# A change to a kernel

A Trainium2 kernel in Tile. Each change is traced through the code before it is run; then its result is given, and at the end why.

## The inputs

From the reference program:

~~~python
D_MODEL = 1024
BATCH = 1
SEQ = 512
DEPTH = 2
HEAD_DIM = 64
H_FOX = 8
H_SB = 8
N_HEADS = H_FOX + H_SB
MIX_WIDTH = N_HEADS * HEAD_DIM
ATTN_IN = 3 * MIX_WIDTH + H_FOX
CONV_WIDTH = D_MODEL
CONV_K = 3
FFN_CONV_K = 3
D_FF = 2816
Q_BLOCK = 128
N_ATTN = (DEPTH + 1) // 2
N_CONV = DEPTH // 2
EPS = 1e-6
kernel_name = 'fox_stickbreak_shortconv_hybrid'
_drawn_inputs = setup_inputs
def setup_inputs(seed: int = 0) -> dict:
    key = jax.random.key(seed)
    ks = jax.random.split(key, 20)
    f32 = jnp.float32
    out_scale = (2 * DEPTH) ** -0.5
    def normal(k, shape, scale):
        return scale * jax.random.normal(k, shape, f32)
    def gain(k, shape):
        return 1.0 + 0.05 * jax.random.normal(k, shape, f32)
    x = jax.random.normal(ks[0], (BATCH, SEQ, D_MODEL), f32)
    attn_norm = gain(ks[1], (N_ATTN, D_MODEL))
    attn_w_in = normal(ks[2], (N_ATTN, D_MODEL, ATTN_IN), D_MODEL ** -0.5)
    attn_f_bias = jnp.linspace(1.0, 6.0, H_FOX, dtype=f32)[None, :] + normal(ks[3], (N_ATTN, H_FOX), 0.1)
    fox_q_gain = gain(ks[4], (N_ATTN, HEAD_DIM))
    fox_k_gain = gain(ks[5], (N_ATTN, HEAD_DIM))
    sb_q_gain = gain(ks[6], (N_ATTN, HEAD_DIM))
    sb_k_gain = gain(ks[7], (N_ATTN, HEAD_DIM))
    attn_w_out = normal(ks[8], (N_ATTN, MIX_WIDTH, D_MODEL), out_scale * MIX_WIDTH ** -0.5)
    conv_norm = gain(ks[9], (N_CONV, D_MODEL))
    conv_w_in = normal(ks[10], (N_CONV, D_MODEL, 3 * CONV_WIDTH), D_MODEL ** -0.5)
    conv_kernel = normal(ks[11], (N_CONV, CONV_K, CONV_WIDTH), CONV_K ** -0.5)
    conv_w_out = normal(ks[12], (N_CONV, CONV_WIDTH, D_MODEL), out_scale * CONV_WIDTH ** -0.5)
    ffn_norm = gain(ks[13], (DEPTH, D_MODEL))
    ffn_w_up = normal(ks[14], (DEPTH, D_MODEL, 2 * D_FF), D_MODEL ** -0.5)
    ffn_conv = normal(ks[15], (DEPTH, FFN_CONV_K, 2 * D_FF), FFN_CONV_K ** -0.5)
    ffn_w_down = normal(ks[16], (DEPTH, D_FF, D_MODEL), out_scale * D_FF ** -0.5)
    return {
        'x': x,
        'attn_norm': attn_norm, 'attn_w_in': attn_w_in, 'attn_f_bias': attn_f_bias,
        'fox_q_gain': fox_q_gain, 'fox_k_gain': fox_k_gain,
        'sb_q_gain': sb_q_gain, 'sb_k_gain': sb_k_gain, 'attn_w_out': attn_w_out,
        'conv_norm': conv_norm, 'conv_w_in': conv_w_in, 'conv_kernel': conv_kernel,
        'conv_w_out': conv_w_out,
        'ffn_norm': ffn_norm, 'ffn_w_up': ffn_w_up, 'ffn_conv': ffn_conv, 'ffn_w_down': ffn_w_down,
    }
def setup_inputs(seed=0):
    import zlib
    import numpy as np
    out = dict(_drawn_inputs(seed))
    spreads = {}
    factors = {'attn_norm': 2.715,
     'fox_q_gain': 8.0,
     'fox_k_gain': 8.0,
     'sb_q_gain': 7.914,
     'sb_k_gain': 8.0,
     'ffn_norm': 2.938,
     'conv_norm': 3.864}
    for name, (base, spread) in spreads.items():
        noise = np.random.default_rng([zlib.crc32(name.encode()), seed]).standard_normal(out[name].shape)
        drawn = base * np.exp(spread * noise) if base else spread * noise
        out[name] = __import__('jax').numpy.asarray(drawn.astype(out[name].dtype))
    for name, factor in factors.items():
        out[name] = (out[name] * factor).astype(out[name].dtype)
    return out
~~~

## The kernel

This version passes the check below. Parts that the changes do not touch are left out, as marked.

~~~python
from contextlib import ExitStack
import concourse.bass as bass
import concourse.tile as tile
from concourse import mybir
from concourse._compat import with_exitstack
from concourse.masks import make_identity
F32 = mybir.dt.float32
F32R = mybir.dt.float32r
BF16 = mybir.dt.bfloat16
I32 = mybir.dt.int32
AF = mybir.ActivationFunctionType
ALU = mybir.AluOpType
AX = mybir.AxisListType
P = 128
S = 512
NB = S // P
D = 1024
ND = D // P
DFF = 2816
NF = DFF // P
HD = 64
EPS = 1e-6
MASKED = -1.0e30
CHUNK = 1056
# ... lines 25 to 31 stand in the diff
        self.turn, self.since = turn, 0.0
class Op:
    def __init__(self, engine, us, fn, rank, mode):
        self.engine, self.us, self.fn, self.rank, self.mode = engine, us, fn, rank, mode
        self.deps, self.slots, self.start, self.done = [], [], None, None
# ... lines 37 to 43 stand in the diff
        self.rings[name] = (size, [], strict)
    def op(self, engine, us, fn, r=(), w=(), rank=0.0, mode=None, ahead=()):
        o = Op(engine, us, fn, rank, mode or ("full" if engine == "PE" else None))
        o.ahead, o.index = list(ahead), len(self.ops)
        seen = set()
        for key in r:
            seen.update(self.wrote.get(key, ()))
        for key in w:
            seen.update(self.wrote.get(key, ()))
            seen.update(self.read.get(key, ()))
        for key in r:
            self.read.setdefault(key, []).append(o)
        for key in w:
            self.wrote[key], self.read[key] = [o], []
        o.deps = [d for d in self.ops if d in seen] if len(seen) > 8 else list(seen)
        for key in (*r, *w):
            slot = key if isinstance(key, Slot) else key[0] if isinstance(key, tuple) and isinstance(key[0], Slot) else None
            if slot is not None and slot not in o.slots:
                o.slots.append(slot)
                slot.ops.append(o)
        self.ops.append(o)
        return o
    def lands(self, o, on):
# ... lines 67 to 79 stand in the diff
    def order(self):
        left = {o: len(o.deps) for o in self.ops}
        users = {}
        for o in self.ops:
            for d in o.deps:
                users.setdefault(d, []).append(o)
        waiting = {}
        for o in self.ops:
            if not left[o]:
                waiting.setdefault(o.engine, []).append(o)
        free, mode, stream, table, out = {}, [None], [0.0], "sigmoid", []
        self.at = {}
        while any(waiting.values()):
            best = None
            for engine, ops in waiting.items():
# ... lines 95 to 106 stand in the diff
                        found.append((t, o))
# ... lines 108 to 117 stand in the diff
            t, o = best
            engine, us = o.engine, o.us
            if engine == "PE":
                if mode[0] not in (None, o.mode):
                    us += self.SWITCH
                mode[0] = o.mode
            if engine == "ACT" and o.mode not in (None, table):
                us += self.TABLE
                table = o.mode
            o.start = t
            free[engine] = t + us
            o.done = t + us + self.AFTER[engine]
            if engine == "SP":
                stream[0] = max(stream[0], t + 2.8) + us * 1.1
                free[engine] = t + 0.5
                o.done = stream[0] + 0.1
            for slot in (*o.slots, *o.ahead):
                if slot.number is None:
                    slot.since = self.room(slot)
                    slot.number = len(self.rings[slot.ring][1])
                    self.rings[slot.ring][1].append(slot)
            self.chunk = max(self.chunk, getattr(o, "chunk", 0))
            waiting[engine].remove(o)
            out.append(o)
            for u in users.get(o, ()):
                left[u] -= 1
                if not left[u]:
                    waiting.setdefault(u.engine, []).append(u)
        assert len(out) == len(self.ops), "operations left"
        return out
    def issue(self):
        for o in self.order():
            for slot in (*o.slots, *o.ahead):
                if slot.tile is None:
                    slot.tile = slot.make()
            o.fn()
@with_exitstack
def trunk(
    ctx: ExitStack,
    tc: tile.TileContext,
    x, attn_norm, attn_w_in, attn_f_bias, fox_q_gain, fox_k_gain, sb_q_gain, sb_k_gain,
    attn_w_out, conv_norm, conv_w_in, conv_kernel, conv_w_out, ffn_norm, ffn_w_up,
    ffn_conv, ffn_w_down, out,
):
    nc = tc.nc
    act, dve, pe, pool = nc.scalar, nc.vector, nc.tensor, nc.gpsimd
    const = ctx.enter_context(tc.tile_pool(name="const", bufs=1))
    wp = ctx.enter_context(tc.tile_pool(name="wp", bufs=3))
    work = ctx.enter_context(tc.tile_pool(name="work", bufs=2))
    tiny = ctx.enter_context(tc.tile_pool(name="tiny", bufs=4))
    n_ps, pools = [0], {}
    def bank(tag):
        n_ps[0] += 1
        ps = pools["ps"]
# ... lines 172 to 178 stand in the diff
    heads_in = const.tile([4, P], F32, tag="heads_in", name="heads_in")
    f_bias = const.tile([P, 8], F32, tag="f_bias", name="f_bias")
    for i, g in enumerate((fox_q_gain, fox_k_gain, sb_q_gain, sb_k_gain)):
        nc.gpsimd.dma_start(heads_in[i:i + 1, :].rearrange("o (j d) -> o j d", j=2), g[:, None, :].to_broadcast([1, 2, HD]))
    warm = tiny.tile([P, 1], F32, tag="warm", name="warm", bufs=1)
# ... lines 184 to 196 stand in the diff
        for e in range(2):
# ... lines 198 to 203 stand in the diff
    head_gains = const.tile([P, 4], F32, tag="head_gains", name="head_gains")
    def gain_of(norm, f):
        return gains[:, norm + f:norm + f + 1]
    def ffn_tap(layer, j, t):
        i = (layer * 3 + j) * 44 + t
        return taps[:, i:i + 1]
    def conv_tap(j, t):
        i = 24 + j * 8 + t
        return gains[:, i:i + 1]
    def behind(later, earlier):
        tc.add_manual_dep(
            later.ins, earlier.ins.name,
            mybir.DependencyInfo(mybir.DependencyClass.NoSync, mybir.DependencyReason.DATA), reason="order",
        )
    clock, later, fillers, quota = [0.0], [], [], [0.0]
    def spend(us):
        clock[0] += us
        while later and later[0][0] <= clock[0]:
            later.pop(0)[2]()
    def after(us, fn):
        later.append((clock[0] + us, len(later), fn))
        later.sort(key=lambda e: e[0])
    def flush():
        while later:
            later.pop(0)[2]()
    def fill(us):
        quota[0] += us
        while quota[0] > 0 and fillers:
            before = clock[0]
            if next(fillers[0], None) is None:
                fillers.pop(0)
            quota[0] -= clock[0] - before
# ... lines 236 to 238 left out
    wanted, ready, at, halve = [], [], [0], {}
    def want(dram, k0, nk, c0, n, *more):
        wanted.append((dram, k0, nk, (c0, n) + more))
    def load(i):
        dram, k0, nk, parts = wanted[i]
        n = sum(parts[1::2])
        raw = wp.tile([P, CHUNK], F32, tag="raw", name=f"raw{i}")
        hi = wp.tile([P, CHUNK], F32R, tag="whi", name=f"whi{i}", bufs=3)
        lo = wp.tile([P, CHUNK], F32R, tag="wlo", name=f"wlo{i}", bufs=3)
# ... lines 248 to 254 left out
        def part(a, b):
            at_ = slice(a * n, b * n)
            made = act.activation(hi[:, at_], raw[:, at_], AF.Copy)
            dve.tensor_tensor(lo[:, at_], raw[:, at_], f32(hi[:, at_]), op=ALU.subtract)
            return made
        halve[i] = part, nk
        return [t[:, 0:nk * n].rearrange("p (k c) -> p k c", c=n) for t in (hi, lo)]
    def split_all(i, last=None):
        part, nk = halve.pop(i)
        made = part(0, nk)
        if last is not None:
            behind(made, last)
    def weights(ahead=AHEAD):
        while len(ready) < min(len(wanted), at[0] + 1 + ahead):
            ready.append(load(len(ready)))
            split_all(len(ready) - 1)
        at[0] += 1
        return ready[at[0] - 1]
# ... lines 273 to 278 left out
    def mm3(acc, w, rhs, first, last):
        hi, lo = (turns(x) for x in rhs)
        pe.matmul(acc, w[0], hi, start=first, stop=False)
# ... lines 282 to 284 left out
    h = const.tile([P, ND, S], F32, tag="h", name="h")
    hs_hi = const.tile([P, ND, S], F32R, tag="hs_hi", name="hs_hi")
    hs_lo = const.tile([P, ND, S], F32R, tag="hs_lo", name="hs_lo")
    class Norm:
        def __init__(self, name, base, acc=True):
            self.name, self.base = name, base
            self.row, self.held = None, []
            self.acc = work.tile([P, S], F32, tag="y", name=f"nacc_{name}") if acc else None
        def feed(self, f, src):
            g = gain_of(self.base, f)
# ... lines 295 to 302 left out
        def scale_steps(self, sums):
            made = {}
            def mean():
                made["v"] = tiny.tile([P, NB], F32, tag="nv", name=f"nv_{self.name}")
                self.col = const.tile([P, NB], F32, tag="ncol", name=f"ncol_{self.name}", bufs=2)
                dve.tensor_scalar(made["v"], sums, 1.0 / D, EPS, op0=ALU.mult, op1=ALU.add)
            return [mean] + rsqrt(lambda: self.col, lambda: made["v"], NB, self.name)
        def scale(self, sums):
            for step in self.scale_steps(sums):
                step()
            after(NROWS, self.spread)
        def spread(self):
            self.row = rowp.tile([P, S], F32, tag="nrow", name=f"nrow_{self.name}")
            t = bank("c")
            for b in range(NB):
                pe.transpose(t[:, b * P:(b + 1) * P], self.col[:, b:b + 1].to_broadcast([P, P]), ident)
            act.activation(self.row, t, AF.Copy)
            for fn in self.held:
                fn()
        def scaled(self, fn):
            if self.row is None:
# ... lines 324 to 334 left out
    def rsqrt(dst, v, n, name):
        have = {}
        def t(tag, dt=F32):
            return tiny.tile([P, n], dt, tag=f"{tag}{n}", name=f"{tag}_{name}")
# ... lines 339 to 358 left out
        steps = [half, shifted, guess]
        for i in range(3):
            steps += [square, product, lambda i=i: better(i == 2)]
        return steps
# ... lines 363 to 384 left out
    for o in range(ND):
        for part in (2, 1, 0):
            want(conv_w_in[0], 0, 8, part * D + o * P, P)
# ... lines 388 to 399 left out
    def choose():
        one = const.tile([P, 4, 4], F32, tag="one", name="one")
        pool.memset(one, 0.0)
        for j in range(4):
            for e in range(2):
                pool.affine_select(
                    out=one[:, j, :], in_=one[:, j, :], pattern=[[-1, 4]], compare_op=ALU.not_equal,
                    fill=1.0, base=-(e * HD + 4 * j), channel_multiplier=1,
                )
        both = const.tile([P, 2, 4], F32, tag="both", name="both")
        pool.tensor_tensor(both, one[:, 0::2, :], one[:, 1::2, :], op=ALU.add)
        two = const.tile([P, 4, 2], F32, tag="two", name="two")
        pool.tensor_tensor(two, one[:, :, 0:2], one[:, :, 2:4], op=ALU.add)
        by = const.tile([P, 4], F32, tag="by", name="by")
        pool.tensor_tensor(by, two[:, :, 0], two[:, :, 1], op=ALU.add)
        cols = const.tile([P, 4], F32, tag="cols", name="cols")
# ... lines 416 to 418 left out
        sel = {n: cols[:, i:i + 1] for i, n in enumerate(("hi", "lo", "q", "-k"))}
# ... lines 420 to 422 left out
    gate = const.tile([P, NB, 8], F32, tag="gate", name="gate")
    def mm3_rhs(acc, lhs, w, first, last):
        pe.matmul(acc, lhs[0], w[0], start=first, stop=False)
        pe.matmul(acc, lhs[0], w[1], start=False, stop=False)
        pe.matmul(acc, lhs[1], w[0], start=False, stop=last)
    rx2 = const.tile([P, NB], F32, tag="rx2", name="rx2")
# ... lines 429 to 431 left out
    def load_small():
# ... lines 433 to 437 left out
        for layer in range(2):
            rows = ffn_conv[layer].rearrange("j (t p) -> (j t) p", p=P)
            for half in range(2):
                q.dma_start(taps_in()[:, 2 * layer + half, :], rows[66 * half:66 * (half + 1), :])
    plan = Plan()
    attn = ExitStack()
    ap_ = attn.enter_context(tc.tile_pool(name="attn", bufs=1))
    aps = attn.enter_context(tc.tile_pool(name="aps", bufs=2, space=bass.MemoryType.PSUM))
    names = [0]
    def ring(name, size, pool_, shape, dt=F32, tag=None):
        plan.ring(name, size, name not in ("acc", "turn", "y", "sq"))
# ... lines 449 to 452 left out
        def slot():
# ... lines 454 to 457 left out
    score_ = ring("score", 2, aps, [P, 2, S])
# ... lines 459 to 475 left out
    dl = ap_.tile([P, 4, S], F32R, tag="dl", name="dl")
    dr = ap_.tile([P, S], F32R, tag="dr", name="dr")
# ... lines 478 to 485 left out
    def PE(us, fn, **k):
        return plan.op("PE", us, fn, **k)
    def series(steps, r, w, rank, us=0.075):
        for i, fn in enumerate(steps):
            names[0] += 1
            key = ("series", names[0])
            DVE(us, fn, r=r, w=[key] if i < len(steps) - 1 else [key, *w], rank=rank)
            r = [key]
    CORE, FILLER, EVICT = 0.0, 10000.0, -2.0
    class Weights:
# ... lines 496 to 510 left out
        def load(self, dram, k0, per, cols, i):
# ... lines 512 to 521 left out
            at_ = slice(i * per * n, (i + 1) * per * n)
            plan.op("SP", per * n * P * 4 / 340e3, dma, w=[(self.raw, i)], rank=self.number)
            ACT(act_us(per * n), lambda: act.activation(self.hi.tile[:, at_], self.raw.tile[:, at_], AF.Copy),
                r=[(self.raw, i)], w=[(self.hi, i)], rank=self.rank)
            DVE(dve_us(per * n), lambda: dve.tensor_tensor(
                self.lo.tile[:, at_], self.raw.tile[:, at_], f32(self.hi.tile[:, at_]), op=ALU.subtract),
                r=[(self.raw, i), (self.hi, i)], w=[(self.lo, i)], rank=self.rank)
        def rank(self, plan_):
            return URGENT if self.number <= plan_.chunk + 1 else CORE + 5000.0 + self.number
# ... lines 531 to 533 left out
        def get(self, k, c=slice(None)):
            return tuple(s.tile[:, k * self.n:(k + 1) * self.n][:, c] for s in (self.hi, self.lo))
    URGENT = -1.0
    def dense(bank_, at_, w, k, x, x_keys, first, last, seq, us=0.648, ahead=()):
        def fn():
            plan_at = bank_.tile
            mm3(plan_at, tuple(t[:, at_] for t in w.get(k)), x(), first, last)
        o = PE(us, fn, r=[*w.keys(k), *x_keys], w=[bank_], rank=FILLER + seq, ahead=ahead)
# ... lines 542 to 547 left out
    def load_x(q):
        for i in range(2):
# ... lines 550 to 552 left out
            plan.op("SP", 256 * 1024 / 340e3, dma, w=[(xs[i], q)], rank=0)
    t = turn_()
    PE(4.3, lambda t=t: [pe.matmul(t.tile[:, 0:P], blank, blank, start=True, stop=True) for _ in range(WARM)], w=[t], rank=-30000)
    t = turn_()
    PE(0.2, lambda t=t: pe.transpose(t.tile[:, 0:8], first, ident[0:8, 0:8]), w=[t], rank=-25000)
    DVE(0.1, lambda t=t: dve.tensor_copy(first_gains, t.tile[:, 0:8]), r=[t], w=["first_gains"], rank=-30)
    norm = Norm("n0", 0, acc=False)
    sums0 = const.tile([P, NB], F32, tag="sums0", name="sums0")
    def take(q):
        t = score_()
        for i in range(2):
# ... lines 564 to 567 left out
            PE(0.436, turns_, r=[(xs[0], q), (xs[1], q)], w=[(t, i)], rank=-20000 + f)
# ... lines 569 to 574 left out
    def take_residual(q):
# ... lines 576 to 578 left out
        def dma():
            for f in range(2):
                for i in range(4):
                    c = (2 * q + f) * P + 32 * i
                    with nc.allow_non_contiguous_dma(reason="blocks of 32 by 32"):
# ... lines 584 to 586 left out
        plan.op("SP", 4.0, dma, w=[t], rank=number)
# ... lines 588 to 592 left out
    def squares(b):
        ACT(1.0, lambda: act.activation(misc_at(2048, D), x_tok(b), AF.Square, accum_out=sums0[:, b:b + 1]),
            r=[(xs[b // 2], q) for q in range(4)] + [("hi", ND - 1)], w=[(misc, "sq")], rank=2)
        plan.wrote.setdefault("sums0", []).append(plan.ops[-1])
    def first_norm():
        def square():
            dve.tensor_tensor(rx2, norm.col, norm.col, op=ALU.mult)
        def part():
            dve.tensor_scalar(rx2, rx2, 1.0 / HD, None, op0=ALU.mult)
        series(norm.scale_steps(sums0) + [square, part], ["sums0"], ["rx2"], 2)
    ORDER = (4, 5, 6, 7, 0, 1, 2, 3)
    PLACE = {p: i for i, p in enumerate(ORDER)}
# ... lines 605 to 607 left out
    def project_head(i, w, seq, ahead):
        b = acc_()
        for k in range(ND):
            dense(b, slice(None), w, k, lambda k=k: x_of(k), [("hi", k), ("lo", k)], k == 0, k == ND - 1, seq,
                  ahead=ahead if k == 0 else ())
        return b
    def queries_keys(p, ws, seq):
        fox, at0 = p < 4, CORE + 100 * PLACE[p]
        kept, sqs, got = {}, {}, {}
        banks = {}
        if seq is None:
            b = [acc_() for _ in range(2)]
            for k in range(ND):
                for i in range(2):
                    dense(b[i], slice(None), ws[i], k, lambda k=k: x_of(k), [("hi", k), ("lo", k)], k == 0, k == ND - 1, -FILLER + 20 + k)
            banks = dict(enumerate(b))
        for i in range(2):
            fixed = i == 1 and not fox
# ... lines 626 to 630 left out
            g = head_gains[:, (0 if fox else 2) + (1 - i):][:, 0:1]
# ... lines 632 to 640 left out
            else:
                n = kept[i]
                ACT(0.49, lambda b=b, n=n: act.activation(halves_of(n.tile), sorted_(b.tile), AF.Copy), r=[b], w=[n], rank=EVICT)
                ACT(0.52, lambda n=n, sq=sq: act.activation(sq.tile, n.tile, AF.Square), r=[n], w=[sq], rank=at0)
# ... lines 645 to 650 left out
        PE(0.57, sums, r=[sqs[0], sqs[1]], w=[t_sum], rank=at0 + 2, mode="col", ahead=[mid])
        ACT(0.16, lambda: act.activation(mid.tile, t_sum.tile[:, 0:P], AF.Copy), r=[t_sum], w=[mid], rank=at0 + 2)
        PE(0.11, lambda: pe.transpose(t_sum.tile[:, P:2 * P], mid.tile, ident), r=[mid], w=[t_sum], rank=at0 + 2)
        made = {}
        def scaled():
            made["v"] = tiny.tile([P, NB, 4], F32, tag="qv", name=f"qv{p}")
            dve.tensor_tensor(
                made["v"], t_sum.tile[:, P:2 * P].rearrange("p (b c) -> p b c", b=NB)[:, :, 0:4], rx2[:, :, None].to_broadcast([P, NB, 4]), op=ALU.mult)
        DVE(0.09, scaled, r=[t_sum, "rx2"], w=[("v", p)], rank=at0 + 3)
# ... lines 660 to 663 left out
        def add():
            made["r"] = tiny.tile([P, NB, 2, 2], F32, tag="qr", name=f"qr{p}")
            dve.tensor_scalar(v_(), v_(), EPS, None, op0=ALU.add)
        def by_norm():
            rf = made["r"].rearrange("p b i h -> p b (i h)")
            dve.tensor_tensor(rf, rf, norm.col[:, :, None].to_broadcast([P, NB, 4]), op=ALU.mult)
        series([add] + rsqrt(r_, v_, 16, f"qk{p}") + [by_norm], [("v", p)], [("r", p)], at0 + 3)
        if not fox:
            s = q_scale[p] = scales_()
            DVE(0.075, lambda: dve.tensor_copy(s.tile[:, 0], made["r"][:, :, 1, :]), r=[("r", p)], w=[(s, 0)], rank=at0 + 6)
            DVE(0.075, lambda: dve.tensor_scalar(s.tile[:, 1], made["r"][:, :, 1, :], -1.0, None, op0=ALU.mult),
                r=[("r", p)], w=[(s, 1)], rank=at0 + 6)
        for i in kept:
            t, wide, n = turn_(), y_(), kept[i]
            def spread(wide=wide, i=i):
                pool.tensor_copy(
                    wide.tile.rearrange("p (b h d) -> p b h d", b=NB, h=2),
                    made["r"][:, :, i, :][:, :, :, None].to_broadcast([P, NB, 2, HD]))
            plan.op("POOL", 0.9, spread, r=[("r", p)], w=[wide], rank=at0 + 4)
            def rows(t=t, wide=wide):
# ... lines 684 to 686 left out
            PE(0.436, rows, r=[wide], w=[t], rank=at0 + 4, ahead=[hi, lo])
            g = head_gains[:, (0 if fox else 2) + (1 - i):][:, 0:1]
            DVE(0.66, lambda t=t, n=n, g=g: dve.scalar_tensor_tensor(
                n.tile, n.tile, g, t.tile, op0=ALU.mult, op1=ALU.mult), r=[t, "head_gains"], w=[n], rank=at0 + 5)
            ACT(0.52, lambda n=n, hi=hi: act.activation(hi.tile, n.tile, AF.Copy), r=[n], w=[hi], rank=at0 + 5)
            DVE(0.6, lambda n=n, hi=hi, lo=lo: dve.tensor_tensor(lo.tile, n.tile, f32(hi.tile), op=ALU.subtract), r=[n, hi], w=[lo], rank=at0 + 5)
# ... lines 693 to 696 left out
    def value_columns(g):
        hs_ = HEADS[g]
        cols = []
        for half in range(2):
            own = hs_[half * len(hs_) // 2:(half + 1) * len(hs_) // 2]
            for hd in own:
                if cols and cols[-2] + cols[-1] == 2 * D + hd * HD:
                    cols[-1] += HD
                else:
                    cols += [2 * D + hd * HD, HD]
# ... lines 707 to 709 left out
    def values(g, ws, seq):
        heads, v = HEADS[g], v_()
        n = len(heads) * HD
        for j, hd in enumerate(heads):
            v_at[hd] = v, j * HD
        extra = 8 if g == GATED else 0
        for b in range(NB):
            bank_ = acc_()
            tok = slice(b * P, (b + 1) * P)
            for k in range(ND):
                w = ws[k // 4]
                def fn(b=b, k=k, w=w, bank_=bank_, tok=tok):
                    mm3_rhs(bank_.tile[:, 0:n + extra], (hs_hi[:, k, tok], hs_lo[:, k, tok]), [turns(t) for t in w.get(k % 4)], k == 0, k == ND - 1)
                o = PE(3 * max(0.113, (n + extra) / 2400 + 0.004), fn, r=[*w.keys(k % 4), ("hi", k), ("lo", k)], w=[bank_], rank=FILLER + seq, ahead=[v])
                o.chunk = w.number
            def out_v(b=b, bank_=bank_):
                src = sorted_(bank_.tile[:, 0:n + extra])
                act.activation(
                    v.tile[:, b, 0:n].rearrange("p (two c) -> p two c", two=2), src[:, :, 0:n // 2], AF.Copy, scale=norm.col[:, b:b + 1])
            ACT(act_us(n) + 0.1, out_v, r=[bank_, "rx2"], w=[(v, b)], rank=EVICT)
            if g == GATED:
                def out_gate(b=b, bank_=bank_):
                    src = sorted_(bank_.tile[:, 0:n + extra])[:, :, n // 2:]
                    to, bias = (t.rearrange("p (two c) -> p two c", two=2) for t in (gate[:, b, :], f_bias))
                    dve.scalar_tensor_tensor(to, src, norm.col[:, b:b + 1], bias, op0=ALU.mult, op1=ALU.add)
                DVE(0.1, out_gate, r=[bank_, "rx2", "f_bias"], w=[("gate", b)], rank=EVICT)
    class Part:
        def __init__(self, slot, i):
            self.slot, self.i, self.key = slot, i, (slot, i)
        @property
        def tile(self):
            return self.slot.tile[:, self.i, :]
        @property
        def f(self):
            return f32(self.tile)
    def decay():
        m, a, up_, down, z, zz, q = (tiny.tile([P, NB, 8], F32, tag=n, name=n, bufs=1) for n in ("gm", "ga", "gu", "gd", "gz", "gzz", "gq"))
        t = turn_()
        wide, cum, hi, lo = (Part(room, i) for i in range(4))
        both = wide
        at0 = CORE + 250
        DVE(0.1, lambda: dve.scalar_tensor_tensor(a, gate, -1.0, gate, op0=ALU.mult, op1=ALU.max), r=[("gate", b) for b in range(NB)], w=["ga"], rank=at0)
        def soft():
            act.activation(up_, a, AF.Sigmoid)
            act.activation(down, a, AF.Sigmoid, scale=-1.0)
        ACT(0.2, soft, r=["ga"], w=["gs"], rank=at0, mode="sigmoid")
        steps = [
            lambda: dve.scalar_tensor_tensor(z, up_, 2.0, down, op0=ALU.mult, op1=ALU.add),
            lambda: dve.reciprocal(z, z),
            lambda: dve.tensor_tensor(z, z, down, op=ALU.mult),
            lambda: dve.tensor_tensor(zz, z, z, op=ALU.mult),
            lambda: dve.tensor_scalar(q, zz, 1.0 / 17, None, op0=ALU.mult),
        ]
        for c in (15, 13, 11, 9, 7, 5, 3):
            steps.append(lambda c=c: dve.scalar_tensor_tensor(q, q, 1.0 / c, zz, op0=ALU.add, op1=ALU.mult))
        steps += [
            lambda: dve.scalar_tensor_tensor(q, q, 1.0, z, op0=ALU.add, op1=ALU.mult),
            lambda: dve.tensor_scalar(m, gate, 0.0, None, op0=ALU.min),
# ... lines 768 to 773 stand in the diff
            for j in range(4):
                dve.tensor_copy(to[:, :, :, 4 * j:4 * j + 4], m.rearrange("p b (q e) -> p b e q", e=2))
        DVE(0.5, spread, r=["gm"], w=[wide.key], rank=at0)
        def turned():
            for b in range(NB):
                pe.transpose(t.tile[:, b * P:(b + 1) * P], wide.f[:, b * P:(b + 1) * P], ident)
        PE(0.436, turned, r=[wide.key], w=[t], rank=at0)
        DVE(1.15, lambda: dve.tensor_tensor_scan(cum.f, t.tile, wide.f, 0.0, op0=ALU.add, op1=ALU.bypass), r=[t, wide.key], w=[cum.key], rank=at0)
        ACT(0.52, lambda: act.activation(hi.tile, cum.f, AF.Copy), r=[cum.key], w=[hi.key], rank=at0)
        DVE(0.6, lambda: dve.tensor_tensor(lo.tile, cum.f, hi.f, op=ALU.subtract), r=[cum.key, hi.key], w=[lo.key], rank=at0)
        DVE(0.4, lambda: dve.tensor_scalar(lo.f, lo.f, sel["lo"], None, op0=ALU.mult), r=[lo.key], w=[lo.key], rank=at0)
        DVE(0.66, lambda: dve.scalar_tensor_tensor(both.f, hi.f, sel["hi"], lo.f, op0=ALU.mult, op1=ALU.add), r=[hi.key, lo.key], w=[both.key], rank=at0)
        for p in range(4):
            DVE(0.4, lambda p=p: dve.tensor_scalar(dl[:, p, :], both.f, sel["q", p], sel["k", p], op0=ALU.mult, op1=ALU.add), r=[both.key], w=[("dl", p)], rank=at0)
        DVE(0.4, lambda: dve.tensor_scalar(dr, both.f, sel["-k"], sel["q"], op0=ALU.mult, op1=ALU.add), r=[both.key], w=["dr"], rank=at0)
    def attend(p):
        fox, at0 = p < 4, CORE + 100 * PLACE[p] + 10
# ... lines 791 to 821 stand in the diff
                if fox:
                    top, total, inv = tops_(), totals_(), invs_()
                    DVE(dve_us(2 * n), lambda ss=ss, top=top, off=off, n=n: dve.reduce_max(
                        top.tile, ss.tile[:, :, off:off + n], axis=AX.X, negate=True), r=[ss], w=[top], rank=at_)
                    for e in range(2):
                        ACT(act_us(n) + 0.19, lambda ss=ss, e=e, top=top, total=total, off=off, n=n, w=ws[e]: act.activation(
                            w.tile[:, 0:n], ss.tile[:, e, off:off + n], AF.Exp, bias=top.tile[:, e:e + 1], accum_out=total.tile[:, e:e + 1]),
                            r=[ss, top], w=[ws[e], (total, e)], rank=at_, mode="exp")
                    DVE(0.09, lambda total=total, inv=inv: dve.reciprocal(inv.tile, total.tile), r=[(total, 0), (total, 1)], w=[inv], rank=at_)
                    for e in range(2):
                        DVE(dve_us(n, 0.52) + 0.06, lambda e=e, w=ws[e], inv=inv, n=n: dve.tensor_scalar(
                            w.tile[:, 0:n], w.tile[:, 0:n], inv.tile[:, e:e + 1], None, op0=ALU.mult), r=[inv], w=[ws[e]], rank=at_)
                else:
                    for e in range(2):
                        rest, w, scale = rest_(), ws[e], q_scale[p]
                        ACT(act_us(n) + 0.09, lambda ss=ss, e=e, rest=rest, off=off, n=n, b=b, scale=scale: act.activation(
                            rest.tile[:, 0:n], ss.tile[:, e, off:off + n], AF.Sigmoid, scale=scale.tile[:, 1, b, e:e + 1]),
                            r=[ss, (scale, 1)], w=[rest], rank=at_, mode="sigmoid")
                        ACT(act_us(n) + 0.09, lambda ss=ss, e=e, w=w, off=off, n=n, b=b, scale=scale: act.activation(
                            w.tile[:, 0:n - 1], ss.tile[:, e, off:off + n - 1], AF.Sigmoid, scale=scale.tile[:, 0, b, e:e + 1]),
                            r=[ss, (scale, 0)], w=[w], rank=at_, mode="sigmoid")
                        plan.op("POOL", 0.1, lambda w=w, n=n: pool.memset(w.tile[:, n - 1:n], 0.0), w=[(w, "end")], rank=at_)
                        def scan(rest=rest, n=n):
                            back = rest.tile[:, 1:n][:, ::-1]
                            dve.tensor_tensor_scan(back, back, eye[:, S - n + 1:S][:, ::-1], 0.0, op0=ALU.mult, op1=ALU.max)
                        DVE(0.06 + 2 * n / 960, scan, r=[rest], w=[rest], rank=at_)
                        DVE(dve_us(n), lambda rest=rest, w=w, n=n: dve.tensor_tensor(
                            w.tile[:, 0:n - 1], w.tile[:, 0:n - 1], rest.tile[:, 1:n], op=ALU.mult), r=[rest], w=[w], rank=at_)
                groups = ((0, 1),) if b < 2 else ((0,), (1,))
                for es in groups:
                    t = turn_()
                    def turned(t=t, es=es, b=b, ws=ws):
                        for i, e in enumerate(es):
                            for k in range(b + 1):
                                at_ = i * (b + 1) * P + k * P
                                pe.transpose(t.tile[:, at_:at_ + P], ws[e].tile[:, k * P:(k + 1) * P], ident)
                    PE(0.109 * (b + 1) * len(es), turned, r=[x_ for e in es for x_ in (ws[e], (ws[e], "end"))], w=[t], rank=at_ + 0.1, ahead=[pt])
# ... lines 859 to 861 left out
                    ACT(act_us(len(es) * n), copied, r=[t], w=[(pt, b, es[0])], rank=at_ + 0.1)
        bank_ = score_()
        i = PLACE[p]
        def weighed():
            for k in range(NB):
                for e in range(2):
                    v, at_ = v_at[2 * p + e]
                    pe.matmul(
                        bank_.tile[:, 0, :][e * HD:(e + 1) * HD, k * P:], v.tile[:, k, at_:at_ + HD], pt.tile[:, e, 4 * k:3 * k + NB, :],
                        start=k == 0, stop=k == NB - 1)
        PE(2.25, weighed, r=[(pt, b, e) for b in range(NB) for e in range(2) if b > 1 or e == 0]
           + [(v_at[2 * p + e][0], b) for e in range(2) for b in range(NB)], w=[bank_], rank=at0 + 5, mode="col")
        hi, j = big[i // 4], i % 4
        lo, lo_key = (o_lo0[:, j, :], ("o_lo", j)) if i < 4 else (dl[:, p, :], ("dl", p))
        ACT(0.48, lambda: act.activation(hi.tile[:, j, :], bank_.tile[:, 0, :], AF.Copy), r=[bank_], w=[(hi, j)], rank=EVICT)
        DVE(0.6, lambda: dve.tensor_tensor(lo, bank_.tile[:, 0, :], f32(hi.tile[:, j, :]), op=ALU.subtract), r=[bank_, (hi, j)], w=[lo_key], rank=EVICT)
    def output(g, ws, seq, done):
        for o in range(ND):
            b = acc_()
            w = ws[o // 2]
            for j in range(4):
                p = ORDER[4 * g + j]
                lo_key = ("o_lo", j) if g == 0 else ("dl", p)
                def x_(j=j, p=p):
                    return big[g].tile[:, j, :], (o_lo0[:, j, :] if g == 0 else dl[:, p, :])
                dense(b, slice((o % 2) * P, (o % 2 + 1) * P), w, j, x_, [(big[g], j), lo_key], j == 0, j == 3, seq)
            done(o, b)
    def residual(o, b):
        def fn():
            own = halves_of(h[:, o, :])
            dve.tensor_tensor(own, sorted_(b.tile), own, op=ALU.add)
# ... lines 893 to 913 left out
    def out_weights(g):
        rows = 4 - 4 * g
        return [Weights(w_out, rows, 4, (o * P, 2 * P)) for o in range(0, ND, 2)]
# ... lines 917 to 926 left out
    def head_gains_in():
        t = turn_()
        PE(0.2, lambda: pe.transpose(t.tile[:, 0:4], heads_in, ident[0:4, 0:4]), r=[("hi", 6)], w=[t], rank=9)
        def fn():
            dve.tensor_copy(head_gains, t.tile[:, 0:4])
            for i in (0, 2):
                dve.tensor_scalar(head_gains[:, i:i + 1], head_gains[:, i:i + 1], HD ** -0.5, None, op0=ALU.mult)
        DVE(0.4, fn, r=[t], w=["head_gains"], rank=1)
    head_gains_in()
    room, *big = [big_() for _ in range(3)]
# ... lines 937 to 940 left out
    def small_loads():
        plan.op("POOL", 9.0, lambda: nc.gpsimd.dma_start(f_bias, attn_f_bias.to_broadcast([P, 8])), w=["f_bias"], rank=0)
        plan.op("POOL", 13.0, load_small, w=[(misc, "small")], rank=1)
        t, t2 = turn_(), turn_()
        PE(0.2, lambda: pe.transpose(t.tile[:, 0:48], misc_at(0, P)[0:48, :], ident[0:48, 0:48]), r=[(misc, "small")], w=[t], rank=CORE + 40)
# ... lines 946 to 949 left out
        PE(0.4, turned, r=[(misc, "small")], w=[t2], rank=CORE + 40)
# ... lines 951 to 953 left out
    for i, p in enumerate(ORDER):
# ... lines 955 to 967 left out
    with tc.manual_schedule():
        plan.issue()
    for w in early:
        ready.append([w.view(t, 0, w.per) for t in (w.hi, w.lo)])
    attn.close()
    pools["ps"] = ctx.enter_context(tc.tile_pool(name="ps", bufs=3, space=bass.MemoryType.PSUM))
    rowp = ctx.enter_context(tc.tile_pool(name="rowp", bufs=1))
# ... lines 975 to 977 left out
    def residual_into(o, acc, nxt):
        own = halves_of(h[:, o, :])
        dve.tensor_tensor(own, sorted_(acc), own, op=ALU.add)
        nxt.feed(o, h[:, o, :])
    def scaled(y, acc, norm):
        dve.tensor_tensor(halves_of(y), sorted_(acc), halves_of(norm.row), op=ALU.mult)
    def up(layer, norm, a_hi, a_lo):
        def gate(j, accs):
            u = []
            for half, acc in enumerate(accs):
                y = work.tile([P, S], F32, tag="y", name=f"y{layer}{j}{half}")
                scaled(y, acc, norm)
                t = work.tile([P, S], F32, tag=f"u{half}", name=f"u{layer}{j}{half}", bufs=2 + half)
# ... lines 991 to 1003 left out
    with tc.tile_pool(name="mlp0", bufs=1) as mp:
# ... lines 1005 to 1017 left out
    with tc.tile_pool(name="mix", bufs=1) as mp:
        y_hi = mp.tile([P, ND, S], F32R, tag="y_hi", name="y_hi")
        y_lo = mp.tile([P, ND, S], F32R, tag="y_lo", name="y_lo")
        def mix(o, accs, norm):
# ... lines 1022 to 1027 left out
            t = work.tile([P, S], F32, tag="u1", name=f"ct{o}", bufs=3)
# ... lines 1029 to 1033 left out
        for o in range(ND):
            accs = []
            for part in range(3):
                accs.append(bank("bab"[part]))
# ... lines 1038 to 1047 left out
    with tc.tile_pool(name="mlp1", bufs=1) as mp:
        a_hi, a_lo = mlp_tiles(mp)
        up(1, norm, a_hi, a_lo)
        def turned_out(f):
            t = mp.tile([P, S], F32, tag="turned", name=f"turned{f}", bufs=2)
            dve.transpose(t, h[:, f, :])
            for i in range(4):
                c = f * P + 32 * i
                with nc.allow_non_contiguous_dma(reason="blocks of 32 by 32"):
# ... lines 1057 to 1059 left out
        for c in range(2):
            accs = [bank("ab"[b % 2]) for b in range(NB)]
            kept = {}
            def step(acc, k, b, w, cols=slice(0, S), first=0, last=NF - 1):
                tok = slice(b * P, (b + 1) * P)
# ... lines 1065 to 1071 left out
            def add(b, acc, cols=slice(0, S)):
                own = halves_of(kept[b][:, cols])
# ... lines 1074 to 1116 left out
~~~

## The check

Each version is built for the chip and then run in the instruction-level simulator with its race detector on. The run must end, and the outputs must be finite and agree with the reference within bounds. A version can fail by a data race, a semaphore race, a deadlock, NaN or inf, wrong values, a read of memory that it has not written, or a refusal by the build. The simulator fills memory that was never written with NaN and refuses most reads of bytes that still belong to an earlier tile. Tile gives a tile its slot at its first write; tiles of one tag take their slots in the order in which the code first writes them, while other ready work may be reordered; a deadlock over slots is found when the kernel is built. The race detector takes semaphore waits and drains, with what follows from them, as order. Queue order serves between TensorE's matmuls and transposes, except in the row-tile case below; on another engine it does not order a compute instruction's write after an earlier compute instruction's read, whatever the distance. It also counts as data races, when nothing orders them, two engines on one PSUM bank and 32-partition quadrant, reads included; two matmuls from different row tiles of one tiling mode into one bank and quadrant; and two Pool instructions in which different Q7 cores both read or both write the same 16 partitions, the cores being counted from each operand's start partition. A wait on an engine's compute instruction covers its earlier compute instructions. Most reads of SBUF or PSUM bytes last written under another tensor's name are refused, padding included.

## Change 1, to the kernel above

~~~diff
--- before.py
+++ after.py
@@ -25,7 +25,7 @@
 AHEAD = 2
 WARM = 36
 NSUMS, NROWS, SUM_STEP = 4.0, 3.0, 0.6
-UNITS = ((0, 1), (2,), (3,))
+VISITS = (((3,),), ((0, 1), (2,)))
 class Slot:
     def __init__(self, ring, make, turn):
         self.ring, self.make, self.tile, self.number, self.ops = ring, make, None, None, []
@@ -37,7 +37,7 @@
         self.ahead, self.index = [], 0
 class Plan:
     AFTER = {"PE": 0.21, "DVE": 0.12, "ACT": 0.15, "POOL": 0.1, "SP": 0.0}
-    SWITCH, TABLE = 0.09, 1.28
+    SWITCH, TABLE, HOLD = 0.19, 1.28, 4.0
     def __init__(self):
         self.ops, self.wrote, self.read, self.rings, self.chunk = [], {}, {}, {}, 0
     def ring(self, name, size, strict):
@@ -67,13 +67,13 @@
         if on == o.engine == "PE":
             return o.start
         return o.done + (0.02 if on == "PE" and o.engine in ("ACT", "DVE") else 0.0)
-    def room(self, slot):
+    def room(self, slot, more=0):
         size, taken, strict = self.rings[slot.ring]
-        if strict and slot.turn != len(taken):
+        if strict and slot.turn != len(taken) + more:
             return None
-        if len(taken) < size:
+        if len(taken) + more < size:
             return 0.0
-        before = taken[len(taken) - size]
+        before = taken[len(taken) + more - size]
         if any(o.start is None for o in before.ops):
             return None
         return max(o.done for o in before.ops)
@@ -95,12 +95,14 @@
                 found = []
                 for o in ops:
                     t = max([free.get(engine, 0.0)] + [self.lands(d, engine) for d in o.deps])
+                    asked = {}
                     for slot in (*o.slots, *o.ahead):
                         room = slot.since
                         if slot.number is None:
-                            room = self.room(slot)
+                            room = self.room(slot, asked.get(slot.ring, 0))
                             if room is None:
                                 break
+                            asked[slot.ring] = asked.get(slot.ring, 0) + 1
                         if slot in o.slots:
                             t = max(t, room)
                     else:
@@ -108,10 +110,16 @@
                 if not found:
                     continue
                 soon = min(t for t, _ in found) + 0.03
-                t, o = min(
-                    ((t, o) for t, o in found if t <= soon),
-                    key=lambda e: (engine != "PE" or e[1].mode == "full" or e[1].mode != mode[0],
-                                   e[1].rank(self) if callable(e[1].rank) else e[1].rank, e[1].index))
+                def first(e):
+                    t, o = e
+                    rank = o.rank(self) if callable(o.rank) else o.rank
+                    if engine != "PE" or mode[0] is None:
+                        return 0, 0, rank, o.index
+                    if mode[0] != "full":
+                        return o.mode == "full", o.mode != mode[0], rank, o.index
+                    ready = max([self.lands(d, engine) for d in o.deps] + [s.since for s in o.slots])
+                    return o.mode == "col" and t - ready < self.HOLD, 0, rank, o.index
+                t, o = min(((t, o) for t, o in found if t <= soon), key=first)
                 if best is None or t < best[0]:
                     best = t, o
             assert best is not None, "no operation can go on"
@@ -172,7 +180,7 @@
         return ps.tile([P, S], F32, tag=tag, name=f"ps{tag}{n_ps[0]}", bufs={"a": 2, "b": 4, "c": 2}[tag])
     def f32(ap):
         return ap.bitcast(F32)
-    blank = tiny.tile([P, P], BF16, tag="blank", name="blank", bufs=1)
+    blank = const.tile([P, P], BF16, tag="blank", name="blank")
     nc.vector.memset(blank, 0.0)
     first = const.tile([8, P], F32, tag="first", name="first")
     act.dma_start(first, attn_norm[0].rearrange("(t p) -> t p", p=P))
@@ -184,13 +192,11 @@
     act.activation(warm, blank[:, 0:1], AF.Sigmoid)
     ident = const.tile([P, P], F32, tag="ident", name="ident")
     make_identity(nc, ident)
-    eye = const.tile([P, S], BF16, tag="eye", name="eye")
+    eye = const.tile([P, S + HD], BF16, tag="eye", name="eye")
     pool.memset(eye, 0.0)
-    ident16 = eye[:, S - P:S]
-    make_identity(nc, ident16)
-    mask = const.tile([P, P], BF16, tag="mask", name="mask")
-    pool.memset(mask, 0.0)
-    pool.affine_select(out=mask, in_=mask, pattern=[[-1, P]], compare_op=ALU.is_ge, fill=MASKED, base=0, channel_multiplier=1)
+    at_eye = S - P
+    make_identity(nc, eye[:, at_eye:S])
+    masks = [blank, const.tile([P, P], BF16, tag="crossed", name="crossed")]
     head_ones = const.tile([P, 2, 32], F32, tag="head_ones", name="head_ones")
     pool.memset(head_ones, 0.0)
     for i in range(2):
@@ -198,6 +204,11 @@
             pool.memset(head_ones[e * HD:(e + 1) * HD, i, 2 * i + e:2 * i + e + 1], 1.0)
     ones = const.tile([P, 1], F32, tag="ones", name="ones")
     pool.memset(ones, 1.0)
+    def make_masks():
+        own, crossed = masks
+        pool.memset(crossed, 0.0)
+        for part, base in ((own, 0), (crossed[HD:], 0), (crossed[0:HD], HD)):
+            pool.affine_select(out=part, in_=part, pattern=[[-1, P]], compare_op=ALU.is_ge, fill=MASKED, base=base, channel_multiplier=1)
     gains = const.tile([P, 48], F32, tag="gains", name="gains")
     taps = const.tile([P, 4 * 66], F32, tag="taps", name="taps")
     first_gains = const.tile([P, 8], F32, tag="first_gains", name="first_gains")
@@ -768,6 +779,7 @@
             lambda: dve.scalar_tensor_tensor(m, q, -2.0, m, op0=ALU.mult, op1=ALU.add),
         ]
         series(steps, ["gs"], ["gm"], at0)
+        plan.op("POOL", 1.6, make_masks, w=["masks"], rank=at0)
         plan.op("POOL", 0.6, lambda: pool.memset(wide.f, 0.0), w=[wide.key], rank=at0)
         def spread():
             to = wide.f.rearrange("p (b e c) -> p b e c", b=NB, e=2)
@@ -791,31 +803,42 @@
         (k_hi, k_lo), (q_hi, q_lo) = halves[p][0], halves[p][1]
         pt = pt_()
         steps = 4 if fox else 3
-        for unit in UNITS:
-            ss = score_()
-            offs = {b: sum((c + 1) * P for c in unit if c < b) for b in unit}
-            def scores(unit=unit, ss=ss, offs=offs):
-                for n_b, b in enumerate(unit):
-                    n, off = (b + 1) * P, offs[b]
-                    tok = slice(b * P, n)
-                    passes = [(q_hi, k_hi), (q_hi, k_lo), (q_lo, k_hi)]
-                    for step in range(steps):
-                        for e in range(2):
-                            rows = slice(e * HD, (e + 1) * HD)
-                            if step < 3:
-                                ql, kl = (s.tile for s in passes[step])
-                                ql, kl = ql[rows, tok], kl[rows, 0:n]
-                            else:
-                                ql, kl = dl[rows, p, tok], dr[rows, 0:n]
-                            pe.matmul(ss.tile[:, e, off:off + n], ql, kl, start=n_b == 0 and step == 0,
-                                      stop=not fox and step == 2 and n_b == len(unit) - 1, skip_group_check=True)
+        tiles = {}
+        for visit in VISITS:
+            for unit in visit:
+                tiles[unit] = score_(), {b: sum((c + 1) * P for c in unit if c < b) for b in unit}
+            def scores(visit=visit):
+                for unit in visit:
+                    ss, offs = tiles[unit]
+                    for n_b, b in enumerate(unit):
+                        n, off = (b + 1) * P, offs[b]
+                        tok = slice(b * P, n)
+                        passes = [(q_hi, k_hi), (q_hi, k_lo), (q_lo, k_hi)]
+                        for step in range(steps):
+                            for e in range(2):
+                                rows = slice(e * HD, (e + 1) * HD)
+                                if step < 3:
+                                    ql, kl = (s.tile for s in passes[step])
+                                    ql, kl = ql[rows, tok], kl[rows, 0:n]
+                                else:
+                                    ql, kl = dl[rows, p, tok], dr[rows, 0:n]
+                                pe.matmul(ss.tile[:, e, off:off + n], ql, kl, start=n_b == 0 and step == 0,
+                                          stop=not fox and step == 2 and n_b == len(unit) - 1, skip_group_check=True)
                 if fox:
-                    for n_b, b in enumerate(unit):
-                        for e in range(2):
-                            at_ = offs[b] + b * P
-                            pe.matmul(ss.tile[:, e, at_:at_ + P], ident16, mask, start=False, stop=n_b == len(unit) - 1, skip_group_check=True)
-            us = sum(steps * ((b + 1) * P / 2400 + 0.025 if b else 0.133) for b in unit) + (len(unit) * 0.13 + 0.09 if fox else 0.0)
-            PE(us, scores, r=[q_hi, q_lo, k_hi, k_lo] + ([("dl", p), "dr"] if fox else []), w=[ss], rank=at0 + 0.2 * unit[0], mode="row")
+                    for unit in visit:
+                        ss, offs = tiles[unit]
+                        for n_b, b in enumerate(unit):
+                            for part in range(2):
+                                for e in range(2):
+                                    at_ = offs[b] + b * P
+                                    rows, shift = slice(e * HD, (e + 1) * HD), HD * (part - e)
+                                    pe.matmul(ss.tile[:, e, at_:at_ + P], eye[rows, at_eye - shift:S - shift], masks[part != e][rows, :], start=False,
+                                              stop=part == 1 and n_b == len(unit) - 1, skip_group_check=True)
+            blocks = [b for unit in visit for b in unit]
+            us = sum(steps * ((b + 1) * P / 2400 + 0.016 if b else 0.1) + (0.14 if fox else 0.0) for b in blocks)
+            PE(us, scores, r=[q_hi, q_lo, k_hi, k_lo] + ([("dl", p), "dr", "masks"] if fox else []), w=[tiles[unit][0] for unit in visit],
+               rank=at0 + 0.2 * blocks[0], mode="row")
+        for unit, (ss, offs) in tiles.items():
             for b in unit:
                 n, off, at_ = (b + 1) * P, offs[b], at0 + 0.2 * b
                 ws = [w_() for _ in range(2)]
~~~

### Trace

1. Hunks in order.
- `VISITS`: score units regrouped; the second visit holds two `score` slots (`ring("score", 2, aps, [P, 2, S])`, two banks each) in one PE op.
- `SWITCH`, `HOLD`, `room(more)`, `asked`, `first`: planner only, changing issue order and slot accounting.
- `blank` moves from `tiny` to `const`.
- `eye` grows to `[P, 576]` bf16; `ident16` and `mask` go; `masks = [blank, crossed]`.
- `make_masks`: one Pool memset, three `affine_select`s, issued in `decay` as `w=["masks"]`.
- `attend`: mask matmuls become K=64 row-tile matmuls, 4 per block instead of 2; `tiles` order is (3,), (0,1), (2,).

2. Planner, `room`. In a strict ring the second visit has turns n+1 and n+2; `asked` gives more=0 then more=1, so `slot.turn != len(taken) + more` holds false for both. With size 2 and more=1, `before = taken[len(taken)-1]`, in range. The visit waits until every op of the (3,) slot has started. Those ops (reduce_max, Exp, Sigmoid) need `w_`, `tops_`, `rest_` slots; the second loop runs over `tiles.items()` in the order (3,), (0,1), (2,), so block 3 takes the earliest turns and no cycle arises. After choice, `slot.since = self.room(slot)` runs per slot with the first already appended, which matches more=1. The later `bank_ = score_()` waits for the (0,1) slot's readers only. An index overrun would need an op asking more slots of a ring than its size; the ring sizes are left out.

3. `first`: `s.since for s in o.slots` is 0.0 from the constructor, and every branch returns a 4-tuple. It changes order only.

4. `eye` users. The scan still reads `eye[:, S - n + 1:S]`; the identity still sits at columns 384..511 (`at_eye = S - P`), so the values are unchanged. Columns 512..575 are written by `pool.memset(eye, 0.0)`. Growth: `eye` +128 B, `crossed` replaces `mask`, `blank` moves 256 B between pools; small.

5. `blank` reused as `own`. Written by `nc.vector.memset(blank, 0.0)`, read by `warm` and by the 36 warm-up matmuls, then rewritten in place by Pool. The plan has no key for that WAR, but Tile tracks it by tile and emits the wait. Could Pool's wait cycle? `make_masks` has no plan dependencies and rank 250, so it issues early; the warm-up matmuls have rank -30000 and depend on nothing from Pool. If the plan issued `make_masks` first, the warm-ups would read masked values into a scratch `turn_` tile; (-1e30)² sums overflow fp32 to inf there, though later users overwrite it. The warm-up op has t=0, and PE's waiting list versus Pool's decides ties; Pool first runs `small_loads`-ranked work (rank 0, 1) if ready, so the masks come later than the warm-up.

6. Mask values. `own`: p - c >= 0 keeps 0, else MASKED. `crossed[0:64]`, base 64: local p + 64 - c, the mask rows 64..127. `crossed[64:]`, base 0: with the channel counted from the operand's start, local p - c, the mask rows 0..63. Matmul, out[m,c] = sum over k of lhsT[k,m]·rhs[k,c]:
- e=0, part=0: shift 0, `eye[0:64, 384:512]`, selects m=k; `blank[0:64]` gives rows 0..63.
- e=0, part=1: shift 64, `eye[0:64, 320:448]`, one at m=k+64; `crossed[0:64]` gives rows 64..127.
- e=1, part=0: shift -64, `eye[64:128, 448:576]`, partition 64+k has its one at column 448+k, m=k; `crossed[64:]` gives rows 0..63.
- e=1, part=1: `eye[64:128, 384:512]`, m=64+k; `blank[64:]`.
The sum is the full causal mask. Zero times -1e30 is zero, finite. Whether the channel index is relative to the slice start, the Trainium skill does not say; the base choice is right for the relative reading.

7. PSUM banks across row tiles. Head e always uses `rows = slice(e*HD, (e+1)*HD)` and writes `ss.tile[:, e, ...]`, so bank e of a score tile only ever receives row tile e, including the new mask matmuls. Two tiles of a visit are separate live tiles in separate banks. Across slot reuse, bank e again meets row tile e, and the new writer waits on readers which waited on the old writer. `weighed` writes bank 0 in column mode after the same readers. This closes on `ss.tile[:, e, at_:at_ + P]` paired with `eye[rows, ...]`.

8. Written-bits. Unit (0,1): block 0 at columns 0..127 with start, block 1 at 128..383 without start, bits clear so it overwrites; mask targets are 0..127 and 128+128=256..383. Unit (2,): start clears only its own bank; mask at 256..383. Unit (3,): 384..511. All mask matmuls write 128 partitions onto set bits and accumulate. `stop` comes on part 1 of the last block.

9. Pool against Pool in `make_masks`. Sequence: memset `crossed` (all 128), select `own`, select `crossed[64:]`, select `crossed[0:64]`. The Trainium skill, GPSIMD Engine Reference, warns that consecutive Pool instructions are no barrier between Q7 cores. The check counts cores from each operand's start partition, and counts two instructions where different cores both read or both write the same 16 partitions. `crossed[64:]` starts at 64, so cores 0..3 serve partitions 64..127. The memset of `crossed` wrote those with cores 4..7, but the select depends on it by RAW and Tile waits. That wait covers all earlier Pool instructions up to the memset, not the select on `own`, which comes after it.

10. The select on `own` reads and writes partitions 64..127 with cores 4..7; the next instruction, on `crossed[64:]`, reads and writes partitions 64..127 with cores 0..3. They are different tiles, so no data dependency exists, and its wait for data names only the memset. The rule is worded by partitions, not by bytes, so the pair matches it unless Tile adds a wait. `crossed[64:]` then `crossed[0:64]` touch disjoint partitions.

11. Existing analogue: `pool.memset(head_ones[64:128, ...])` beside the memset of `ones` over 128 partitions also has different cores writing partitions 64..127, on different tiles, with no data edge in the printed lines, and the run passes. This shows Tile orders such Pool pairs by its own edge, or that the rule needs overlapping bytes; under either reading step 10 is not a reported race. The printed lines do not show which, so some risk remains. The following `pool.memset(wide.f, 0.0)` is the same kind of pair.

12. Removed block: the `mask` set-up leaves; its RAW into PE is replaced by the `"masks"` key plus Tile's tracking. `decay` must be called before the fox `attend`s for the key to bind, as with `"dr"`.

13. Weighing. Values, banks, bits and ring turns close in the code. The riskiest new accesses are the row-tile mask matmuls, closed by the pairing of `rows` with bank e, and the offset Pool select, which Tile's wait on the memset closes only against the memset. A race from the Pool core rule or the new order ranks next, then wrong values from the channel base. The forecast is a pass.

Verdict before the run: it passes the check (chance of passing: 66 in 100).

### Result

The version passed the check.

## Why change 1 passed

A near version failed with a data race:

~~~text
PsumBankConflict: PSUM bank conflict (core 0): PE WRITE(score_418_1951) and the earlier PE WRITE(score_418_1951) both use PSUM bank 2, partitions 0-31, and nothing orders them: the earlier instruction is PE instruction #924 and engine PE is only synchronized with PE instructions through #888. PSUM collision: two Tensor Engine matmuls from different row tiles (stationary operands at SBUF partitions 0 and 64, tiling mode 64x128) write the same PSUM bank quadrant (partitions 0-127 and 0-127) without ordering. The PE array runs different row tiles of one tiling mode concurrently; on trn2 this is NRT error 1004 (PSUM_COLLISION) at 4 or more fp32 columns per matmul and silently wrong sums at 1-2 c [cut]
~~~

From that version to this one (the hunks that bear on the fault; 2 others are left out):

~~~diff
--- before.py
+++ after.py
@@ -193,11 +193,9 @@
     ident = const.tile([P, P], F32, tag="ident", name="ident")
     make_identity(nc, ident)
-    eye = const.tile([P, S], BF16, tag="eye", name="eye")
+    eye = const.tile([P, S + HD], BF16, tag="eye", name="eye")
     pool.memset(eye, 0.0)
-    ident16 = eye[:, S - P:S]
-    make_identity(nc, ident16)
-    mask = const.tile([P, P], BF16, tag="mask", name="mask")
-    pool.memset(mask, 0.0)
-    pool.affine_select(out=mask, in_=mask, pattern=[[-1, P]], compare_op=ALU.is_ge, fill=MASKED, base=0, channel_multiplier=1)
+    at_eye = S - P
+    make_identity(nc, eye[:, at_eye:S])
+    masks = [blank, const.tile([P, P], BF16, tag="crossed", name="crossed")]
     head_ones = const.tile([P, 2, 32], F32, tag="head_ones", name="head_ones")
     pool.memset(head_ones, 0.0)
@@ -207,4 +205,9 @@
     ones = const.tile([P, 1], F32, tag="ones", name="ones")
     pool.memset(ones, 1.0)
+    def make_masks():
+        own, crossed = masks
+        pool.memset(crossed, 0.0)
+        for part, base in ((own, 0), (crossed[HD:], 0), (crossed[0:HD], HD)):
+            pool.affine_select(out=part, in_=part, pattern=[[-1, P]], compare_op=ALU.is_ge, fill=MASKED, base=base, channel_multiplier=1)
     gains = const.tile([P, 48], F32, tag="gains", name="gains")
     taps = const.tile([P, 4 * 66], F32, tag="taps", name="taps")
@@ -825,14 +829,13 @@
                         ss, offs = tiles[unit]
                         for n_b, b in enumerate(unit):
-                            for turn in range(2):
+                            for part in range(2):
                                 for e in range(2):
                                     at_ = offs[b] + b * P
-                                    part = (e + turn) % 2
-                                    rows = slice(part * HD, (part + 1) * HD)
-                                    pe.matmul(ss.tile[:, e, at_:at_ + P], ident16[rows, :], mask[rows, :], start=False,
-                                              stop=turn == 1 and n_b == len(unit) - 1, skip_group_check=True)
+                                    rows, shift = slice(e * HD, (e + 1) * HD), HD * (part - e)
+                                    pe.matmul(ss.tile[:, e, at_:at_ + P], eye[rows, at_eye - shift:S - shift], masks[part != e][rows, :], start=False,
+                                              stop=part == 1 and n_b == len(unit) - 1, skip_group_check=True)
             blocks = [b for unit in visit for b in unit]
             us = sum(steps * ((b + 1) * P / 2400 + 0.016 if b else 0.1) + (0.14 if fox else 0.0) for b in blocks)
-            PE(us, scores, r=[q_hi, q_lo, k_hi, k_lo] + ([("dl", p), "dr"] if fox else []), w=[tiles[unit][0] for unit in visit],
+            PE(us, scores, r=[q_hi, q_lo, k_hi, k_lo] + ([("dl", p), "dr", "masks"] if fox else []), w=[tiles[unit][0] for unit in visit],
                rank=at0 + 0.2 * blocks[0], mode="row")
         for unit, (ss, offs) in tiles.items():
~~~

The place most exposed is the fox mask, now added by K=64 matmuls into the score tile. The Trainium skill, PSUM — Partial Sum Buffer, states that two TensorE writes from different row tiles of one tiling mode into one bank and quadrant collide; queue order does not separate them. The line that keeps it right is `rows, shift = slice(e * HD, (e + 1) * HD), HD * (part - e)` with `ss.tile[:, e, at_:at_ + P]` as target. Each `[:, e, :]` is 512 fp32, one bank, and receives only row tile e from score and mask matmuls alike. The other half of the mask comes from `eye` shifted by +64 or -64 columns and from `crossed`, which holds mask rows 64..127 on partitions 0..63 and rows 0..63 on partitions 64..127.

The near version had `part = (e + turn) % 2` and took `rows` from `part`. Turn 0 wrote head 0's bank from partitions 0..63, turn 1 wrote it from 64..127. Its message reports two writes of `score_418_1951` in bank 2, stationary operands at partitions 0 and 64, mode 64x128, #924 unordered past #888. The message names no source line, but the printed score matmuls keep row tile e on bank e, so only the turn 1 mask matmuls bring the other row tile into a bank, against another mask matmul or a score matmul. The chip was not run.

The trace in hindsight. Step 7 decided it, pairing `rows` with bank e. Step 5's number holds: "(-1e30)² sums overflow fp32" is true of the value, 1e60, so it stands. Step 2 rested on left-out ring sizes. Step 5's order of masks after warm-ups rested on a guess about planner ties. Step 6 rested on a slice-relative channel index; the passing values settle it for the simulator. Steps 10 and 11 left the Pool pair on partitions 64..127 open; no race was reported, and the check counts such pairs by partitions, not by bytes, so step 11's second reading has no support; the printed lines do not show which wait orders the pair.

To carry over. When a full-height matmul into a PSUM tile is split into K=64 row tiles, list for each bank and quadrant the start partition of every stationary operand of one tiling mode that writes it, and check that it sees one row tile only unless a wait or an explicit drain lies between.
